# Per-head root refinement moved from GpSimd to VectorE, and the differential-head VectorE order rearranged

A Trainium2 kernel in raw Bass, reviewed for correctness before it was run.

## The reference

~~~python
import math
import jax, jax.numpy as jnp
from jax import lax
import numpy as np
D_MODEL = 2048
BATCH = 1
SEQ = 512
DEPTH = 1
HEAD_DIM = 128
MIX_WIDTH = D_MODEL
N_RET_HEADS = MIX_WIDTH // HEAD_DIM // 2
N_DIFF_HEADS = MIX_WIDTH // HEAD_DIM // 2
RET_DK = HEAD_DIM
RET_DV = HEAD_DIM
RET_WIDTH = N_RET_HEADS * RET_DV
DIFF_DQK = HEAD_DIM // 2
DIFF_DV = HEAD_DIM
DIFF_WIDTH = N_DIFF_HEADS * DIFF_DV
D_FF = 4 * D_MODEL
RET_CHUNK = 128
Q_BLOCK = 128
ROPE_THETA = 500000.0
RET_THETA = 10000.0
DIFF_ROT_DIM = DIFF_DQK // 4
NORM_EPS = 1e-6
GN_EPS = 1e-5
IN_SPLITS = (RET_WIDTH, RET_WIDTH, RET_WIDTH, RET_WIDTH,
             N_DIFF_HEADS * 2 * DIFF_DQK, N_DIFF_HEADS * 2 * DIFF_DQK, DIFF_WIDTH)
IN_WIDTH = sum(IN_SPLITS)
kernel_name = "hybrid_retention_diffattn_block"
def lambda_init(layer_idx):
    return 0.8 - 0.6 * math.exp(-0.3 * layer_idx)
def rms_norm(x, w, eps=NORM_EPS):
    xf = x.astype(jnp.float32)
    y = xf * lax.rsqrt(jnp.mean(xf * xf, axis=-1, keepdims=True) + eps)
    return (y * w.astype(jnp.float32)).astype(x.dtype)
def modulate(h, shift, scale):
    return h * (1.0 + scale[:, None, :]) + shift[:, None, :]
def rotary(x, rot_dim, base):
    T = x.shape[-2]
    pos = jnp.arange(T, dtype=jnp.float32)
    inv = base ** (-jnp.arange(0, rot_dim, 2, dtype=jnp.float32) / rot_dim)
    ang = pos[:, None] * inv[None, :]
    cos = jnp.cos(ang).astype(x.dtype)
    sin = jnp.sin(ang).astype(x.dtype)
    half = rot_dim // 2
    x1 = x[..., :half]
    x2 = x[..., half:rot_dim]
    return jnp.concatenate([x1 * cos - x2 * sin, x2 * cos + x1 * sin, x[..., rot_dim:]], axis=-1)
def retention_chunkwise(q, k, v, log_gamma):
    B, H, T, dk = q.shape
    dv = v.shape[-1]
    C = RET_CHUNK
    NC = T // C
    idx = jnp.arange(C, dtype=jnp.float32)
    rel = idx[:, None] - idx[None, :]
    lg = log_gamma[:, None, None]
    decay = jnp.where(rel[None] >= 0, jnp.exp(jnp.maximum(rel, 0.0)[None] * lg), 0.0)
    xi = jnp.exp((idx + 1.0)[None, :] * log_gamma[:, None])
    zeta = jnp.exp((C - 1.0 - idx)[None, :] * log_gamma[:, None])
    chunk_decay = jnp.exp(C * log_gamma)
    def to_chunks(t):
        return t.reshape(B, H, NC, C, t.shape[-1]).transpose(2, 0, 1, 3, 4)
    def step(S, inp):
        qc, kc, vc = inp
        inner = jnp.einsum('bhid,bhjd->bhij', qc, kc) * decay[None]
        o = jnp.einsum('bhij,bhjv->bhiv', inner, vc)
        o = o + jnp.einsum('bhid,bhdv->bhiv', qc, S) * xi[None, :, :, None]
        S = S * chunk_decay[None, :, None, None] + jnp.einsum(
            'bhjd,bhjv->bhdv', kc * zeta[None, :, :, None], vc)
        return S, o
    S0 = jnp.zeros((B, H, dk, dv), jnp.float32)
    _, o = lax.scan(step, S0, (to_chunks(q), to_chunks(k), to_chunks(v)))
    return o.transpose(1, 2, 0, 3, 4).reshape(B, H, T, dv)
def diff_attention(q, k, v, lam):
    T = q.shape[3]
    nb = T // Q_BLOCK
    scale = DIFF_DQK ** -0.5
    kpos = jnp.arange(T)
    def block(i):
        qb = lax.dynamic_slice_in_dim(q, i * Q_BLOCK, Q_BLOCK, axis=3)
        s = jnp.einsum('bhcqd,bhckd->bhcqk', qb, k) * scale
        qpos = i * Q_BLOCK + jnp.arange(Q_BLOCK)
        mask = kpos[None, :] <= qpos[:, None]
        s = jnp.where(mask, s, -jnp.inf)
        p = jax.nn.softmax(s, axis=-1)
        a = p[:, :, 0] - lam * p[:, :, 1]
        return jnp.einsum('bhqk,bhkd->bhqd', a, v)
    o = lax.map(block, jnp.arange(nb))
    B, H = q.shape[0], q.shape[1]
    return o.transpose(1, 2, 0, 3, 4).reshape(B, H, T, v.shape[-1])
def setup_inputs(seed: int = 0) -> dict:
    key = jax.random.key(seed)
    ks = jax.random.split(key, 18)
    f32 = jnp.float32
    x = jax.random.normal(ks[0], (BATCH, SEQ, D_MODEL), f32)
    c = jax.random.normal(ks[1], (BATCH, D_MODEL), f32)
    w_ada = jax.random.normal(ks[2], (DEPTH, D_MODEL, 6 * D_MODEL), f32) * (0.5 * D_MODEL ** -0.5)
    b_ada = jax.random.normal(ks[3], (DEPTH, 6 * D_MODEL), f32) * 0.02
    norm1_w = 1.0 + 0.05 * jax.random.normal(ks[4], (DEPTH, D_MODEL), f32)
    norm2_w = 1.0 + 0.05 * jax.random.normal(ks[5], (DEPTH, D_MODEL), f32)
    w_in = jax.random.normal(ks[6], (DEPTH, D_MODEL, IN_WIDTH), f32) * D_MODEL ** -0.5
    ret_gn_w = 1.0 + 0.05 * jax.random.normal(ks[7], (DEPTH, RET_WIDTH), f32)
    diff_lq1 = 0.1 * jax.random.normal(ks[8], (DEPTH, DIFF_DQK), f32)
    diff_lk1 = 0.1 * jax.random.normal(ks[9], (DEPTH, DIFF_DQK), f32)
    diff_lq2 = 0.1 * jax.random.normal(ks[10], (DEPTH, DIFF_DQK), f32)
    diff_lk2 = 0.1 * jax.random.normal(ks[11], (DEPTH, DIFF_DQK), f32)
    diff_subln_w = 1.0 + 0.05 * jax.random.normal(ks[12], (DEPTH, DIFF_WIDTH), f32)
    w_out = jax.random.normal(ks[13], (DEPTH, MIX_WIDTH, D_MODEL), f32) * MIX_WIDTH ** -0.5
    w_mlp1 = jax.random.normal(ks[14], (DEPTH, D_MODEL, D_FF), f32) * D_MODEL ** -0.5
    w_mlp2 = jax.random.normal(ks[15], (DEPTH, D_FF, D_MODEL), f32) * D_FF ** -0.5
    final_norm_w = 1.0 + 0.05 * jax.random.normal(ks[16], (D_MODEL,), f32)
    return {"x": x, "c": c, "w_ada": w_ada, "b_ada": b_ada, "norm1_w": norm1_w,
            "norm2_w": norm2_w, "w_in": w_in, "ret_gn_w": ret_gn_w,
            "diff_lq1": diff_lq1, "diff_lk1": diff_lk1, "diff_lq2": diff_lq2,
            "diff_lk2": diff_lk2, "diff_subln_w": diff_subln_w, "w_out": w_out,
            "w_mlp1": w_mlp1, "w_mlp2": w_mlp2, "final_norm_w": final_norm_w}
def reference(x, c, w_ada, b_ada, norm1_w, norm2_w, w_in, ret_gn_w, diff_lq1, diff_lk1,
              diff_lq2, diff_lk2, diff_subln_w, w_out, w_mlp1, w_mlp2, final_norm_w):
    B, T, _ = x.shape
    f32 = jnp.float32
    log_gamma = jnp.log(1.0 - 2.0 ** (-5.0 - jnp.arange(N_RET_HEADS, dtype=f32)))
    split_pts = list(np.cumsum(IN_SPLITS)[:-1])
    silu_c = jax.nn.silu(c)
    for l in range(DEPTH):
        mod = silu_c @ w_ada[l] + b_ada[l]
        sh1, sc1, g1, sh2, sc2, g2 = jnp.split(mod, 6, axis=-1)
        h = modulate(rms_norm(x, norm1_w[l]), sh1, sc1)
        proj = h @ w_in[l]
        rq, rk, rv, rg, dq, dk, dv = jnp.split(proj, split_pts, axis=-1)
        def heads(t, d):
            return t.reshape(B, T, -1, d).transpose(0, 2, 1, 3).astype(f32)
        rq_h = rotary(heads(rq, RET_DK), RET_DK, RET_THETA)
        rk_h = rotary(heads(rk, RET_DK), RET_DK, RET_THETA) * (RET_DK ** -0.5)
        rv_h = heads(rv, RET_DV)
        y_ret = retention_chunkwise(rq_h, rk_h, rv_h, log_gamma)
        mu = jnp.mean(y_ret, axis=-1, keepdims=True)
        var = jnp.mean(jnp.square(y_ret - mu), axis=-1, keepdims=True)
        y_ret = (y_ret - mu) * lax.rsqrt(var + GN_EPS)
        y_ret = y_ret.transpose(0, 2, 1, 3).reshape(B, T, RET_WIDTH) * ret_gn_w[l].astype(f32)
        y_ret = y_ret * jax.nn.silu(rg.astype(f32))
        dq_h = dq.reshape(B, T, N_DIFF_HEADS, 2, DIFF_DQK).transpose(0, 2, 3, 1, 4).astype(f32)
        dk_h = dk.reshape(B, T, N_DIFF_HEADS, 2, DIFF_DQK).transpose(0, 2, 3, 1, 4).astype(f32)
        dq_h = rotary(dq_h, DIFF_ROT_DIM, ROPE_THETA)
        dk_h = rotary(dk_h, DIFF_ROT_DIM, ROPE_THETA)
        dv_h = heads(dv, DIFF_DV)
        lam_init = lambda_init(l)
        lam = (jnp.exp(jnp.sum(diff_lq1[l].astype(f32) * diff_lk1[l].astype(f32)))
               - jnp.exp(jnp.sum(diff_lq2[l].astype(f32) * diff_lk2[l].astype(f32)))
               + lam_init)
        y_dif = diff_attention(dq_h, dk_h, dv_h, lam)
        y_dif = y_dif * lax.rsqrt(jnp.mean(y_dif * y_dif, axis=-1, keepdims=True) + GN_EPS)
        y_dif = y_dif.transpose(0, 2, 1, 3).reshape(B, T, DIFF_WIDTH)
        y_dif = y_dif * diff_subln_w[l].astype(f32) * (1.0 - lam_init)
        mixed = jnp.concatenate([y_ret, y_dif], axis=-1).astype(x.dtype) @ w_out[l]
        x = x + g1[:, None, :] * mixed
        h2 = modulate(rms_norm(x, norm2_w[l]), sh2, sc2)
        mlp = jnp.square(jax.nn.relu(h2 @ w_mlp1[l])) @ w_mlp2[l]
        x = x + g2[:, None, :] * mlp
    return rms_norm(x, final_norm_w)
_drawn_inputs = setup_inputs
def setup_inputs(seed=0):
    import zlib
    import numpy as np
    out = dict(_drawn_inputs(seed))
    spreads = {}
    factors = {'norm1_w': 3.733,
     'ret_gn_w': 8.0,
     'diff_lq1': 5.977,
     'diff_lk1': 64.0,
     'diff_lq2': 64.0,
     'diff_subln_w': 32.2,
     'norm2_w': 8.0,
     'diff_lk2': 8.0}
    for name, (base, spread) in spreads.items():
        noise = np.random.default_rng([zlib.crc32(name.encode()), seed]).standard_normal(out[name].shape)
        drawn = base * np.exp(spread * noise) if base else spread * noise
        out[name] = __import__('jax').numpy.asarray(drawn.astype(out[name].dtype))
    for name, factor in factors.items():
        out[name] = (out[name] * factor).astype(out[name].dtype)
    return out
~~~

## The kernel before

This version passed the check below.

Parts that the change does not touch are left out, as marked.

~~~python
from contextlib import ExitStack
import numpy as np
import concourse.bass as bass
from concourse import mybir
F32 = mybir.dt.float32
F32R = mybir.dt.float32r
BF16 = mybir.dt.bfloat16
ALU = mybir.AluOpType
ACT = mybir.ActivationFunctionType
AX_X = mybir.AxisListType.X
P128 = 128
D = 2048
TOK = 512
KT = D // P128
TB = TOK // P128
HD = 128
NRET = 8
NDIF = 8
DQK = HD // 2
FF = 4 * D
HALF = D // 2
NORM_EPS = 1e-6
GN_EPS = 1e-5
LAM_INIT = 0.8 - 0.6
QK_SCALE = float(DQK) ** -0.5
SQUARE_TOP = 1.8446e19
MEAN_TOP = 2.658e36
FLOOR = -3.0e38
LN_SCALE = 2.0 ** -64
BLOCKS = 8
CHUNK = BLOCKS * P128
NRAW = 4
NW = 2
NADA = 4
NADA_1 = 6
MLP_GROUPS = FF // P128 // BLOCKS
EARLY = 4
FIRST = KT
C_DIF = FIRST + 6 * EARLY + 8 * (NRET - 1 - EARLY)
C_OUT = C_DIF + 6 * NDIF
C_MLP = C_OUT + 2 * KT
PER_GROUP = 4 * BLOCKS
N_CHUNKS = C_MLP + PER_GROUP * MLP_GROUPS
A_RET = 4 * KT
N_ADA = 12 * KT
# ... lines 46 to 51 left out
ADA_LAST = (0, 1, 1, 2, 0, 0)
COLS_6, COLS_8, COLS_LAST = sum(ADA_6), sum(ADA_8), sum(ADA_LAST)
C_LOOP = EARLY * COLS_6
C_LAST = C_LOOP + (NRET - 1 - EARLY) * COLS_8
C_GATE2 = C_LAST + COLS_LAST
assert C_GATE2 == 3 * KT
K_GROUPS = ((0,),) + tuple((k, k + 1) for k in range(1, KT - 1, 2)) + ((KT - 1,),)
GROUP_OF = {k: g for g, ks in enumerate(K_GROUPS) for k in ks}
WHOLE = tuple(range(1, KT, 2))
SPLIT = tuple(k for k in range(KT) if k not in WHOLE)
Y_SPLITS = ((2, 3, 4), (5, 6, 7), (8, 9), (10, 11, 12), (13, 14), (), (15,))
STRIP = [0, 512, 896, 1152]
STRIPS = 1280
ROWS = [0, 128, 384, 768]
V_B1, V_B, V_N1, V_N2, V_FIN, V_HEAD = 0, 32, 96, 112, 128, 144
N_VEC = 160
class Count:
    def __init__(self, base, *terms):
        self.base, self.terms = base, terms
    def __add__(self, n):
        return Count(self.base + n, *self.terms)
    def value(self, per=1, add=0):
        total = self.base // per + add
        for factor, register in self.terms:
# ... lines 76 to 99 left out
def block_kernel(nc, x_t, c, ada, weights, vecs, lams, rot, decay, ident_in, mask_in, out):
    with ExitStack() as ctx:
        def sb(name, shape, dt=F32):
            return ctx.enter_context(nc.sbuf_tensor(name, shape, dt))
        def sem(name):
            return ctx.enter_context(nc.semaphore(name))
# ... lines 106 to 110 left out
        act_lo = act_lo_at.enter_context(nc.sbuf_tensor("act_lo", [P128, KT, TOK], F32R))
# ... lines 112 to 134 left out
        def in_turn(*groups):
            made = []
            for i, group in enumerate(groups):
                stack = ctx if i == len(groups) - 1 else ExitStack()
                made += [stack.enter_context(nc.sbuf_tensor(name, shape, dt)) for name, shape, dt in group]
# ... lines 140 to 156 left out
        def sbh(name, shape, dt=F32):
            return heads.enter_context(nc.sbuf_tensor(name, shape, dt))
# ... lines 159 to 192 left out
        bank = [ctx.enter_context(nc.psum_tensor(f"bank{i}", [P128, TOK], F32)) for i in range(8)]
# ... lines 194 to 302 left out
        def _(pe):
            def split_products(pairs, s):
                w = w_place(s)
                pe.wait_ge(hi_ready, made(s))
                for i, acc, hi, lo, first, _, ready in pairs:
                    if ready is not None:
                        pe.wait_ge(*ready)
                    stationary = w_hi[:, w, i * P128:(i + 1) * P128]
# ... lines 311 to 316 left out
            def tile_chunk(s, b, half):
                split_products([(i, bank[b], act_hi[:, 8 * half + i], act_lo[:, 8 * half + i],
                                 half == 0 and i == 0, half == 1 and i == BLOCKS - 1, None)
                                for i in range(BLOCKS)], s)
            def first_chunk(k):
# ... lines 322 to 330 left out
            def quad_chunk(s, j, ready0):
                split_products([(i, bank[i % 4], act_hi[:, 2 * j + i // 4], act_lo[:, 2 * j + i // 4],
                                 j == 0 and i < 4, j == 7 and i >= 4,
                                 (act_ready, ready0 + 2 * j + i // 4 + 1) if i % 4 == 0 else None)
                                for i in range(BLOCKS)], s)
# ... lines 336 to 409 left out
            def project(h, s0, slots, stage):
                for j in range(slots):
                    late = j == 0 and stage is ret_stage
                    if j in stage and not late:
                        stage[j](h - 1)
                    if j % 2 == 0:
                        pe.wait_ge((q_read, k_read, v_ready, gate_ready)[j // 2], h)
                    tile_chunk(s0 + j, j // 2, j % 2)
                    if late:
                        if isinstance(h, int) and h == 1:
                            pe.wait_ge(gate_ready, 1 + EARLY)
                        stage[j](h - 1)
# ... lines 422 to 440 left out
            for j in range(8):
                if j in dif_stage:
                    dif_stage[j](NRET + NDIF - 1)
                if j == 0:
                    for s, n in ((q_read, 16), (k_read, 16), (v_ready, 16), (gate_ready, NRET)):
                        pe.wait_ge(s, n)
                quad_chunk(Count(C_OUT + j), j, KT)
            with pe.Fori(1, 4) as g:
                for t in range(4):
                    pe.wait_ge(bank_free[t], g)
                    for half in range(2):
                        tile_chunk(Count(C_OUT + 2 * t + half, (8, g)), t, half)
            token_scale(2)
            def up_tile(g, t, q, s):
# ... lines 455 to 499 left out
        def _(act):
            def round_w(s):
                r, w = s.place(NRAW), w_place(s)
                act.wait_ge(raw_landed[r], 16 * s.value(NRAW, 1))
                before = w_before(s)
                if before is not None:
                    act.wait_ge(chunk_done, before)
                nc.scalar.activation(w_hi[:, w], raw[:, r], ACT.Copy).then_inc(hi_ready, 1)
# ... lines 508 to 510 left out
            def modulated_hi(n, k):
                act.wait_ge(hf_ready, KT * n + k + 1)
                shift = mod1[:, k, 1:2] if n == 0 else modr[:, 1, k:k + 1]
                if n == 0 and k in WHOLE:
                    nc.scalar.activation(xy[:, k], hf[:, k % 2], ACT.Identity, bias=shift).then_inc(h_ready, 1)
                nc.scalar.activation(act_hi[:, k], hf[:, k % 2], ACT.Identity, bias=shift).then_inc(act_hi_ready, 1)
# ... lines 517 to 522 left out
            def take_gate(h, source, s_end):
                act.wait_ge(chunk_done, s_end.value())
                to = xy[:, NRET + h] if isinstance(h, int) else xy[:, bass.ds(h + NRET, 1)].squeeze(1)
                nc.scalar.activation(to, source[:], ACT.Silu).then_inc(gate_ready, 1)
            def take_v(h, s_end):
# ... lines 528 to 542 left out
            def take_o(hp):
                act.wait_ge(o_done, hp + 1)
                nc.scalar.activation(sq_hi, ps_a[:], ACT.Square, scale=0.5)
                nc.scalar.activation(sq_head, ps_a[:], ACT.Square, scale=0.5).then_inc(sq_head_ready, 1)
                if not isinstance(hp, int) or hp >= 1:
                    act.wait_ge(y_part_ready, hp)
                nc.scalar.activation(o_sb, ps_a[:], ACT.Copy).then_inc(o_ready, 1)
# ... lines 550 to 559 left out
            def rough_root(hp):
                act.wait_ge(half_ready, 2)
                act.wait_ge(ve_ready, hp + 1)
                nc.scalar.activation(rs0, ve, ACT.Ln, scale=LN_SCALE).then_inc(ln_ready, 1)
                act.wait_ge(ln_ready, hp + 1)
                nc.scalar.activation(rs0, rs0, ACT.Exp, scale=-0.5, bias=ln_shift[:, 0:1]).then_inc(rs0_ready, 1)
            def softmax(hp, blocks, ready, done):
                act.wait_ge(ready, hp - NRET + 1)
# ... lines 568 to 636 left out
            def split_y(k):
# ... lines 638 to 641 left out
                nc.scalar.activation(act_hi[:, k], xy[:, k], ACT.Copy).then_inc(act_hi_ready, 1)
            take_v(NRET + NDIF - 1, Count(C_OUT))
            split_y(0)
            split_y(1)
            for j in range(8):
                if j < 7:
                    round_w(Count(C_OUT + j + 1))
                    if j == 6:
                        round_w(Count(C_OUT + 8))
                    for k in Y_SPLITS[j]:
                        split_y(k)
                if j in dif_stage:
                    dif_stage[j](NRET + NDIF - 1)
            round_w(Count(C_OUT + 9))
            for m in range(4):
                square_x(KT + m, (bank_free[m % 4], m // 4 + 1))
            for g in range(1, 4):
                for t in range(4):
                    for half in range(2 if (g, t) != (1, 0) else 1):
                        round_w(Count(C_OUT + 8 * g + 2 * t + half + (1 if (g, t) != (1, 0) else 2)))
                    m = 4 * g + t
                    square_x(KT + m, (bank_free[m % 4], m // 4 + 1))
# ... lines 664 to 671 left out
            def take_u(g, i, t, s_end):
                n = 8 * g + i
                act.wait_ge(chunk_done, s_end.value())
                if not isinstance(n, int) or n >= 2:
                    act.wait_ge(u_ready, n - 1)
                nc.scalar.activation(relu[:, t % 2], bank[t][:], ACT.Relu).then_inc(relu_ready, 1)
# ... lines 678 to 713 left out
        def _(dve):
            def rest_w(s):
                r, w = s.place(NRAW), w_place(s)
                dve.wait_ge(hi_ready, made(s))
                nc.vector.tensor_tensor(w_lo[:, w], raw[:, r], w_hi[:, w].bitcast(F32), ALU.subtract).then_inc(lo_ready, 1)
            def dot_ada(a, to):
# ... lines 720 to 722 left out
                nc.vector.tensor_tensor_reduce(ada_at(r), ada_at(r), silu_c[:, half * HALF:(half + 1) * HALF],
                                               1.0, 0.0, ALU.mult, ALU.add, to).then_inc(dot_done, 1)
            def dots1(k, e):
                dot_ada(Count(4 * k + e), part1[:, k, e // 2, e % 2:e % 2 + 1])
            def modulation1(g):
                ks = slice(K_GROUPS[g][0], K_GROUPS[g][-1] + 1)
                n = len(K_GROUPS[g])
                dve.wait_ge(dot_done, 4 * ks.stop)
                nc.vector.tensor_tensor(sum1[:, 0:n], part1[:, ks, :, 0], part1[:, ks, :, 1], ALU.add).then_inc(mod_summed, 1)
                dve.wait_ge(mod_summed, g + 1)
                bias = vec[:, V_B1 + 2 * ks.start:V_B1 + 2 * ks.stop].rearrange("p (a b) -> p a b", b=2)
                nc.vector.tensor_tensor(mod1[:, ks], sum1[:, 0:n], bias, ALU.add).then_inc(mod_ready, 1)
                dve.wait_ge(mod_ready, g + 1)
                nc.vector.scalar_tensor_tensor(amul[:, 0, ks], mod1[:, ks, 0], 1.0,
                                               vec[:, V_N1 + ks.start:V_N1 + ks.stop], ALU.add, ALU.mult)\
                    .then_inc(scale_ready, 1)
            def token_mean(n):
                dve.wait_ge(mean_done, n)
                nc.vector.tensor_scalar(tok_v[:], ps_a[:, 0:TB], NORM_EPS, None, ALU.add).then_inc(tok_v_ready, 1)
            def normed(n, k):
                dve.wait_ge(scale_ready, GROUP_OF[k] + 1 if n == 0 else len(K_GROUPS) + 1)
                dve.wait_ge(r_all_ready, n + 1)
                if k >= 2 and n == 0 and k in WHOLE:
                    dve.wait_ge(act_hi_ready, k - 1)
                elif k >= 2:
                    dve.wait_ge(act_ready, 2 * KT + k - 1 if n else SPLIT.index(k - 2) + 1)
                nc.vector.scalar_tensor_tensor(hf[:, k % 2], xy[:, k], amul[:, n, k:k + 1], r_all, ALU.mult, ALU.mult)\
                    .then_inc(hf_ready, 1)
            def modulated_rest(n, k):
                shift = mod1[:, k, 1:2] if n == 0 else modr[:, 1, k:k + 1]
                dve.wait_ge(act_hi_ready, 2 * KT * n + k + 1)
                nc.vector.scalar_tensor_tensor(act_lo[:, k], hf[:, k % 2], shift, act_hi[:, k].bitcast(F32),
                                               ALU.add, ALU.subtract).then_inc(act_ready, 1)
            def whole_rest(k):
                dve.wait_ge(h_ready, WHOLE.index(k) + 1)
                dve.wait_ge(act_hi_ready, k + 1)
                nc.vector.tensor_tensor(act_lo[:, k], xy[:, k], act_hi[:, k].bitcast(F32), ALU.subtract).then_inc(act_ready, 1)
            def sum_square(m):
                dve.wait_ge(sq_ready, m + 1)
                if m % KT:
                    dve.wait_ge(ssq_ready, m)
                    nc.vector.tensor_tensor(ssq, ssq, square_at(m), ALU.add).then_inc(ssq_ready, 1)
                else:
                    nc.vector.tensor_copy(ssq, square_at(m)).then_inc(ssq_ready, 1)
            def rotate(h, src, s_end, read, is_k, dif):
                n = 2 * h + is_k
                dve.wait_ge(chunk_done, s_end.value())
                if is_k:
                    dve.wait_ge(q_ready, h + 1)
                if not isinstance(h, int) or h > 0:
                    dve.wait_ge(v_turned, h)
                    if not is_k:
                        dve.wait_ge(k_ready, h)
                dve.wait_ge(rot_landed, 64 if dif else 32)
                cos, sin = rot_sb[:, 0], rot_sb[:, 1]
                nc.vector.tensor_tensor(rot_a, src[:], cos, ALU.mult)
                if dif:
                    nc.vector.stream_shuffle(rot_b, src[:], [(i + 8) % 16 if i < 16 else i for i in range(32)])\
                        .then_inc(read, 1)
                    dve.wait_ge(read, h + 1)
                    nc.vector.tensor_tensor(rot_b, rot_b, sin, ALU.mult).then_inc(turned, 1)
                    dve.wait_ge(turned, n - 2 * NRET + 1)
                else:
                    nc.vector.tensor_tensor(rot_b[0:64], src[64:128], sin[64:128], ALU.mult)
                    nc.vector.tensor_tensor(rot_b[64:128], src[0:64], sin[0:64], ALU.mult).then_inc(read, 1)
                    dve.wait_ge(read, h + 1)
                nc.vector.tensor_tensor(rot_a, rot_a, rot_b, ALU.add).then_inc(rotated, 1)
            def rotate_q(h, s_end, dif):
                rotate(h, bank[0], s_end, q_read, 0, dif)
            def rotate_k(h, s_end, dif):
                rotate(h, bank[1], s_end, k_read, 1, dif)
            def decay_strips(hp):
                dve.wait_ge(scores_done, hp + 1)
                dve.wait_ge(decay_landed, 16 * hp + 16)
                for jb, (acc, at) in enumerate([(ps_a, 0), (ps_b, 0), (ps_c, 0), (ps_c, 256)]):
                    n = TOK - jb * P128
                    op = nc.vector.tensor_tensor(strips[:, STRIP[jb]:STRIP[jb] + n], acc[:, at:at + n],
                                                 decay_sb[:, 0:n], ALU.mult)
                op.then_inc(strips_ready, 1)
            def rest_v(hp):
                dve.wait_ge(v_hi_ready, hp + 1)
                nc.vector.tensor_tensor(v_lo[:], bank[2][:], v_hi[:].bitcast(F32), ALU.subtract).then_inc(v_ready, 1)
            def means_of_v(hp):
                dve.wait_ge(v_turned, hp + 1)
                nc.vector.reduce_sum(v_sum[:], ps_d[:].rearrange("p (a b) -> p a b", a=TB), AX_X).then_inc(v_summed, 1)
                dve.wait_ge(v_summed, hp + 1)
                nc.vector.tensor_scalar(v_mean[:], v_sum[:], -1.0 / HD, None, ALU.mult).then_inc(v_mean_ready, 1)
            def var_eps(hp):
                dve.wait_ge(var_done, hp + 1)
                nc.vector.tensor_scalar(ve, ps_c[:], 4.0, GN_EPS, ALU.mult, ALU.add).then_inc(ve_ready, 1)
            def finish_ret(hp):
                dve.wait_ge(rs_ready, hp + 1)
                dve.wait_ge(gate_ready, hp + 1)
                if isinstance(hp, int):
                    weight, to, gate = vec[:, V_HEAD + hp:V_HEAD + hp + 1], xy[:, hp], xy[:, NRET + hp]
                else:
                    weight = vec[:, bass.ds(hp + V_HEAD, 1)]
                    to, gate = xy[:, bass.ds(hp, 1)].squeeze(1), xy[:, bass.ds(hp + NRET, 1)].squeeze(1)
                nc.vector.scalar_tensor_tensor(to, o_sb, weight, rs1, ALU.mult, ALU.mult).then_inc(y_part_ready, 1)
                dve.wait_ge(y_part_ready, hp + 1)
                nc.vector.tensor_tensor(to, to, gate, ALU.mult).then_inc(y_ret_ready, 1)
            def clamp_o(hp):
                dve.wait_ge(o_done, hp + 1)
                nc.vector.tensor_scalar(o_sb, ps_a[:], SQUARE_TOP, -SQUARE_TOP, ALU.min, ALU.max).then_inc(o_ready, 1)
            def finish_dif(hp):
                dve.wait_ge(rs_ready, hp + 1)
                nc.vector.scalar_tensor_tensor(rs1, ve, MEAN_TOP, rs1, ALU.is_lt, ALU.mult).then_inc(root_gated, 1)
                dve.wait_ge(root_gated, hp - NRET + 1)
                weight = vec[:, V_HEAD + hp:V_HEAD + hp + 1] if isinstance(hp, int) else vec[:, bass.ds(hp + V_HEAD, 1)]
                to = xy[:, hp] if isinstance(hp, int) else xy[:, bass.ds(hp, 1)].squeeze(1)
                nc.vector.scalar_tensor_tensor(to, o_sb, weight, rs1, ALU.mult, ALU.mult).then_inc(y_dif_ready, 1)
            def row_tops(hp, blocks, scores, found, ready):
                dve.wait_ge(scores, hp + 1 if scores is scores_done else hp - NRET + 1)
                nc.vector.memset(scores_seen[:], 1.0)
                dve.wait_ge(setup_ready, 2)
                for ib, banks, at in blocks:
                    n = (ib + 1) * P128
                    for comp, acc in enumerate(banks):
                        op = nc.vector.tensor_tensor_reduce(acc[:, at:at + n], acc[:, at:at + n], mask[:, TOK - n:], 1.0, FLOOR,
                                                            ALU.add, ALU.max, top[:, 4 * comp + ib:4 * comp + ib + 1])
                op.then_inc(found, 1)
                dve.wait_ge(found, hp - NRET + 1)
                first = blocks[-1][0]
                cols = [t[:].rearrange("p (a b) -> p a b", a=2)[:, :, first:first + 2] for t in (ntop, top)]
                nc.vector.tensor_scalar(cols[0], cols[1], -QK_SCALE, None, ALU.mult).then_inc(ready, 1)
            def tops1(hp):
                row_tops(hp, [(3, (ps_a, ps_b), 0), (2, (ps_c, ps_d), 0)], scores_done, top_ready, ntop_ready)
            def tops2(hp):
                row_tops(hp, [(1, (ps_a, ps_b), 0), (0, (ps_a, ps_b), 256)], scores2_done, top2_ready, ntop2_ready)
            def factors(hp):
# ... lines 853 to 856 left out
                dve.wait_ge(lam_ready, 1)
                nc.vector.tensor_scalar(r_first[:], rtotal[:, 4:8], neg_lam[:, 0:1], None, ALU.mult).then_inc(r_first_ready, 1)
            def combine(hp):
                dve.wait_ge(second_ready, hp - NRET + 1)
                for ib in range(TB):
                    cols = slice(ROWS[ib], ROWS[ib] + (ib + 1) * P128)
                    op = nc.vector.scalar_tensor_tensor(prob[:, 0, cols], prob[:, 0, cols], rtotal[:, ib:ib + 1],
                                                        prob[:, 1, cols], ALU.mult, ALU.add)
                op.then_inc(diff_ready, 1)
            def diff_strips(hp):
# ... lines 867 to 873 left out
            def modulation_sum(n, col, width, dots):
                dve.wait_ge(dot_done, dots)
                nc.vector.tensor_tensor(sumr[:, 0:width], partr[:, 0:width, 0], partr[:, 0:width, 1], ALU.add)\
                    .then_inc(modr_summed, 1)
                dve.wait_ge(modr_summed, n)
                flat = modr[:].rearrange("p a b -> p (a b)")
                to = flat[:, bass.ds(col, width)] if not isinstance(col, int) else flat[:, col:col + width]
                bias = vec[:, bass.ds(col + V_B, width)] if not isinstance(col, int) else vec[:, V_B + col:V_B + col + width]
                nc.vector.tensor_tensor(to, sumr[:, 0:width], bias, ALU.add).then_inc(modr_ready, 1)
            def head_ret(h, s0, slots, dif=False):
                part = 0
                for j in range(len(slots)):
                    if j == 1:
                        means_of_v(h - 1)
                    rest_w(s0 + (j + 1))
                    if j == 0:
                        rest_v(h - 1)
                    if j == 1:
                        if not isinstance(h, int) or h > 1:
                            finish_ret(h - 2)
                    if j == 2:
                        rotate_q(h, s0 + 2, dif)
                    if j == 4:
                        var_eps(h - 1)
                        rotate_k(h, s0 + 4, dif)
                    for _ in range(slots[j]):
                        modulation_rest(ada_phase(h) + 2 * part, part)
                        part += 1
                    if j == 0:
                        decay_strips(h - 1)
                first, end = ada_phase(h), ada_phase(h) + 2 * sum(slots)
                col = COLS_8 * h + (C_LOOP - COLS_8 * (EARLY + 1)) if not isinstance(h, int) else (first.base - A_RET) // 2
                modulation_sum(h, col, sum(slots), end.value())
            def head_dif(h, s0):
                for j in range(6):
                    if j == 3:
                        diff_strips(h - 1)
                    rest_w(s0 + (j + 1))
                    if j == 0:
                        tops1(h - 1)
                        rest_v(h - 1)
                    if j == 1:
                        tops2(h - 1)
                        if isinstance(h, int) and h == NRET + 1:
                            finish_ret(h - 2)
                        else:
                            finish_dif(h - 2)
                        factors(h - 1)
                    if j == 2:
                        combine(h - 1)
                        rotate_q(h, s0 + 2, True)
                    if j == 4:
                        clamp_o(h - 1)
                        rotate_k(h, s0 + 4, True)
                    if j == 5:
                        var_eps(h - 1)
            nc.vector.memset(ones[:], 1.0).then_inc(const_ready, 1)
            nc.vector.memset(inv_d[:], 1.0 / D).then_inc(const_ready, 1)
            dve.wait_ge(const_ready, 1)
            nc.vector.tensor_scalar(inv_hd[:], ones[:], 1.0 / HD, None, ALU.mult).then_inc(const_ready, 1)
            for m in range(KT):
                sum_square(m)
            dve.wait_ge(ident_landed, 16)
            nc.vector.tensor_copy(ident_r[:], v_tok[:, 0]).then_inc(const_ready, 1)
            dve.wait_ge(vec_landed, 16)
            dve.wait_ge(silu_ready, 1)
            dots1(0, 0)
            token_mean(1)
            dots1(0, 1)
            dots1(0, 2)
            dots1(0, 3)
            modulation1(0)
            for g, ks in enumerate(K_GROUPS):
# ... lines 947 to 954 left out
                for k in ks:
                    if k in SPLIT:
                        rest_w(Count(k))
                for k, e in dots[2:]:
                    dots1(k, e)
# ... lines 960 to 965 left out
                if g == 4:
                    dve.wait_ge(lam_landed, 16)
                    for e in range(2):
                        op = nc.vector.tensor_tensor_reduce(lam_prod[:, e], lam_in[:, 2 * e], lam_in[:, 2 * e + 1], 1.0, 0.0,
                                                            ALU.mult, ALU.add, lam_sum[:, e:e + 1])
                    op.then_inc(lam_dotted, 1)
                    dif_w = vec[:, V_HEAD + NRET:V_HEAD + NRET + NDIF]
                    nc.vector.tensor_scalar(dif_w, dif_w, 1.0 - LAM_INIT, None, ALU.mult).then_inc(setup_ready, 1)
            rest_w(Count(FIRST))
            dve.wait_ge(lam_exped, 1)
            nc.vector.tensor_scalar(neg_lam[:], lam_exp[:, 1:2], lam_exp[:, 0:1], LAM_INIT, ALU.subtract, ALU.subtract)\
                .then_inc(lam_ready, 1)
            for k in WHOLE:
                whole_rest(k)
            rotate_q(0, Count(FIRST), False)
            rotate_k(0, Count(FIRST), False)
            for h in range(1, EARLY + 1):
                head_ret(h, Count(FIRST + 6 * (h - 1)), ADA_6)
            with dve.Fori(EARLY + 1, NRET) as h:
                head_ret(h, Count(C_DIF - 8 * NRET, (8, h)), ADA_8)
            head_ret(NRET, Count(C_DIF), ADA_LAST, dif=True)
            dve.wait_ge(modr_ready, NRET)
            nc.vector.scalar_tensor_tensor(amul[:, 1], modr[:, 2], 1.0, vec[:, V_N2:V_N2 + KT], ALU.add, ALU.mult)\
                .then_inc(scale_ready, 1)
            head_dif(NRET + 1, Count(C_DIF + 6))
            with dve.Fori(0, 3) as i:
                for e in range(2):
                    head_dif(2 * i + (NRET + 2 + e), Count(C_DIF + 12 + 6 * e, (12, i)))
            def split_y(k):
                dve.wait_ge(act_hi_ready, KT + k + 1)
                nc.vector.tensor_tensor(act_lo[:, k], xy[:, k], act_hi[:, k].bitcast(F32), ALU.subtract).then_inc(act_ready, 1)
            rest_v(NRET + NDIF - 1)
            split_y(0)
            split_y(1)
            hp = NRET + NDIF - 1
            for j in range(8):
                if j < 7:
                    rest_w(Count(C_OUT + j + 1))
                if j == 0:
                    tops1(hp)
                if j == 1:
                    tops2(hp)
                    finish_dif(hp - 1)
                    factors(hp)
                if j == 2:
                    combine(hp)
                if j == 3:
                    diff_strips(hp)
                if j == 4:
                    clamp_o(hp)
                if j == 5:
                    var_eps(hp)
                if j == 6:
                    finish_dif(hp)
                if j < 7:
                    if j == 6:
                        rest_w(Count(C_OUT + 8))
                    for k in Y_SPLITS[j]:
                        split_y(k)
            def residual(part, m, t, s_end):
                dve.wait_ge(chunk_done, s_end.value())
                if isinstance(m, int):
                    to, gate_col = xy[:, m], modr[:, part, m:m + 1]
                else:
                    to, gate_col = xy[:, bass.ds(m, 1)].squeeze(1), modr[:, part, bass.ds(m, 1)]
                nc.vector.scalar_tensor_tensor(to, bank[t][:], gate_col, to, ALU.mult, ALU.add).then_inc(bank_free[t], 1)
            def residual_out(m, s_end):
                dve.wait_ge(x_landed[m // 2], 32)
                residual(0, m, m % 4, s_end)
            for m in range(4):
                residual_out(m, Count(C_OUT + 8))
                if m == 0:
                    rest_w(Count(C_OUT + 9))
                sum_square(KT + m)
            for g in range(1, 4):
                for t in range(4):
                    for half in range(2 if (g, t) != (1, 0) else 1):
                        rest_w(Count(C_OUT + 8 * g + 2 * t + half + (1 if (g, t) != (1, 0) else 2)))
                    m = 4 * g + t
                    residual_out(m, Count(C_OUT + 2 * m + 2))
                    sum_square(KT + m)
                    if m in (8, 12):
# ... lines 1048 to 1058 left out
            for j in range(8):
                if j < 7:
                    for k in range(2 * j + 2, 2 * j + 4):
                        normed(1, k)
                    for k in range(2 * j + 2, 2 * j + 4):
                        modulated_rest(1, k)
                rest_w(Count(C_MLP + j + 1))
            def rest_u(g, i, t):
                n = 8 * g + i
                dve.wait_ge(relu_ready, n + 1)
                nc.vector.tensor_tensor(usq[:, t % 2], relu[:, t % 2], relu[:, t % 2], ALU.mult).then_inc(usq_ready, 1)
                dve.wait_ge(usq_ready, n + 1)
                dve.wait_ge(u_hi_ready, n + 1)
                nc.vector.tensor_tensor(u_lo[:, i], usq[:, t % 2], u_hi[:, i].bitcast(F32), ALU.subtract).then_inc(u_ready, 1)
            def up_quad(g, q, s0):
                for t in range(4):
                    for half in range(2):
                        rest_w(s0 + (2 * t + half + 1))
                    rest_u(g, 4 * q + t, t)
            def down_group(s0):
                with dve.Fori(0, 4) as q:
                    for t in range(4):
                        done = Count(s0.base + t + 1, *s0.terms, (4, q))
                        rest_w(done)
                        residual(3, 4 * q + t, t, done)
            for t in range(4):
# ... lines 1085 to 1100 left out
            for m in range(KT):
                if m < KT - 1:
                    rest_w(Count(s0 + 17 + m))
                residual(3, m, m % 4, Count(s0 + 17 + m))
                if m >= 1:
                    take_tile(m - 1)
                sum_square(2 * KT + m)
            take_tile(KT - 1)
            token_mean(3)
            dve.wait_ge(tok_r_ready, 3)
            dve.wait_ge(tile_ready, KT)
            for tb in range(3):
                tile = rows_out[:, tb]
                nc.vector.tensor_scalar(tile, tile, tok_r[:, tb:tb + 1], None, ALU.mult).then_inc(scaled_v, 1)
        @block.gpsimd
        def _(pool):
            def token_root(n):
                pool.wait_ge(tok_v_ready, n)
                nc.gpsimd.tensor_tensor(tok_r[:], tok_v[:], minus_half[:], ALU.pow).then_inc(tok_r_ready, 1)
            def rest_rotated(n, to_hi, to_lo, ready):
                pool.wait_ge(rotated_hi, n)
                nc.gpsimd.tensor_tensor(to_lo[:], rot_a, to_hi[:].bitcast(F32), ALU.subtract).then_inc(ready, 1)
            def rest_q(h):
                rest_rotated(2 * h + 1, q_hi, q_lo, q_ready)
            def rest_k(h):
                rest_rotated(2 * h + 2, k_hi, k_lo, k_ready)
            def square_rest(hp):
                pool.wait_ge(sq_head_ready, hp + 1)
                nc.gpsimd.tensor_tensor(sq_lo, sq_head, sq_hi.bitcast(F32), ALU.subtract).then_inc(sq_lo_ready, 1)
            def refine_root(hp):
                pool.wait_ge(rs0_ready, hp + 1)
                nc.gpsimd.tensor_tensor(rs1, ve, rs0, ALU.mult).then_inc(newton, 1)
                pool.wait_ge(newton, 3 * hp + 1)
                nc.gpsimd.tensor_tensor(rs1, rs1, rs0, ALU.mult).then_inc(newton, 1)
                pool.wait_ge(newton, 3 * hp + 2)
                nc.gpsimd.tensor_scalar(rs1, rs1, -0.5, 1.5, ALU.mult, ALU.add).then_inc(newton, 1)
                pool.wait_ge(newton, 3 * hp + 3)
                nc.gpsimd.tensor_tensor(rs1, rs1, rs0, ALU.mult).then_inc(rs_ready, 1)
            nc.gpsimd.memset(ln_shift[:], 0.5 * float(np.log(LN_SCALE))).then_inc(half_ready, 1)
            nc.gpsimd.memset(minus_half[:], -0.5).then_inc(half_ready, 1)
            pool.wait_ge(half_ready, 2)
            token_root(1)
            rest_q(0)
            rest_k(0)
            for h in range(1, NRET + 1):
                rest_q(h)
                square_rest(h - 1)
                rest_k(h)
                refine_root(h - 1)
            for h in range(NRET + 1, NRET + NDIF):
                rest_q(h)
                square_rest(h - 1)
                rest_k(h)
                refine_root(h - 1)
            square_rest(NRET + NDIF - 1)
            refine_root(NRET + NDIF - 1)
            token_root(2)
            token_root(3)
def blocks_of(w):
    k, m = w.shape
    return w.reshape(k // P128, P128, m // P128, P128).transpose(0, 2, 1, 3)
def tile_chunks(blocks, ms):
    n_k = blocks.shape[0]
    b = blocks[:, ms].reshape(n_k // BLOCKS, BLOCKS, len(ms), P128, P128)
    return b.transpose(2, 0, 3, 1, 4).reshape(-1, P128, CHUNK)
def first_chunks(blocks, ms):
    return blocks[:, ms].transpose(0, 2, 1, 3).reshape(-1, P128, CHUNK)
def quad_chunks(blocks, ms):
    b = blocks[:, ms].reshape(8, 2, 4, P128, P128)
    return b.transpose(0, 3, 1, 2, 4).reshape(-1, P128, CHUNK)
def weight_chunks(w_in, w_out, w1, w2):
    b_in, b_out, b_up, b_down = (blocks_of(w) for w in (w_in, w_out, w1, w2))
    first = [0, NRET, 2 * NRET] + [3 * NRET + h for h in range(EARLY + 1)]
    order = [[h, NRET + h, 2 * NRET + h] + ([3 * NRET + h] if h > EARLY else []) for h in range(1, NRET)]
    order += [[4 * NRET + d, 4 * NRET + NDIF + d, 4 * NRET + 2 * NDIF + d] for d in range(NDIF)]
    parts = [first_chunks(b_in, first)] + [tile_chunks(b_in, ms) for ms in order]
    parts += [quad_chunks(b_out, [0, 1, 2, 3]), tile_chunks(b_out, list(range(4, KT)))]
    for g in range(MLP_GROUPS):
        ms = list(range(BLOCKS * g, BLOCKS * g + BLOCKS))
        parts += [quad_chunks(b_up, ms[:4]), tile_chunks(b_up, ms[4:])] if g == 0 else [tile_chunks(b_up, ms)]
# ... lines 1181 to 1195 left out
def rotary_tables():
# ... lines 1197 to 1201 left out
    out[0, 0] = np.tile(np.cos(ang), (2, 1))
# ... lines 1203 to 1207 left out
    for at in (0, DQK):
        out[1, 0, at:at + rot_dim] = np.tile(np.cos(ang), (2, 1))
# ... lines 1210 to 1216 left out
def kernel(x, c, w_ada, b_ada, norm1_w, norm2_w, w_in, ret_gn_w, diff_lq1, diff_lk1, diff_lq2, diff_lk2,
# ... lines 1218 to 1235 left out
    aps = [nc.dram_tensor(name, a.shape, mybir.dt.from_np(a.dtype), kind="ExternalInput").ap()
           for name, a in arrays.items()]
    out = nc.dram_tensor("out", (TOK, D), F32, kind="ExternalOutput").ap()
# ... lines 1239 to 1242 left out
~~~

## The change

The Newton step that sharpens the rough inverse square root of each head's variance moves from four GpSimd instructions to three fused VectorE instructions. VectorE consumes the result anyway, so this removes one cross-engine hop per head. In the differential heads the score maxima now go ahead of the weight-remainder subtraction, so that softmax can start earlier. The normalisation of the head before moves from slot 1 to slot 3, where VectorE is off the softmax critical path.

~~~diff
--- before.py
+++ after.py
@@ -809,9 +809,17 @@
                 nc.vector.tensor_scalar(v_mean[:], v_sum[:], -1.0 / HD, None, ALU.mult).then_inc(v_mean_ready, 1)
             def var_eps(hp):
                 dve.wait_ge(var_done, hp + 1)
                 nc.vector.tensor_scalar(ve, ps_c[:], 4.0, GN_EPS, ALU.mult, ALU.add).then_inc(ve_ready, 1)
+            def refine_root(hp):
+                dve.wait_ge(rs0_ready, hp + 1)
+                nc.vector.scalar_tensor_tensor(rs1, ve, -0.5, rs0, ALU.mult, ALU.mult).then_inc(newton, 1)
+                dve.wait_ge(newton, 2 * hp + 1)
+                nc.vector.tensor_tensor(rs1, rs1, rs0, ALU.mult).then_inc(newton, 1)
+                dve.wait_ge(newton, 2 * hp + 2)
+                nc.vector.scalar_tensor_tensor(rs1, rs1, 1.5, rs0, ALU.add, ALU.mult).then_inc(rs_ready, 1)
             def finish_ret(hp):
+                refine_root(hp)
                 dve.wait_ge(rs_ready, hp + 1)
                 dve.wait_ge(gate_ready, hp + 1)
                 if isinstance(hp, int):
                     weight, to, gate = vec[:, V_HEAD + hp:V_HEAD + hp + 1], xy[:, hp], xy[:, NRET + hp]
@@ -824,8 +832,9 @@
             def clamp_o(hp):
                 dve.wait_ge(o_done, hp + 1)
                 nc.vector.tensor_scalar(o_sb, ps_a[:], SQUARE_TOP, -SQUARE_TOP, ALU.min, ALU.max).then_inc(o_ready, 1)
             def finish_dif(hp):
+                refine_root(hp)
                 dve.wait_ge(rs_ready, hp + 1)
                 nc.vector.scalar_tensor_tensor(rs1, ve, MEAN_TOP, rs1, ALU.is_lt, ALU.mult).then_inc(root_gated, 1)
                 dve.wait_ge(root_gated, hp - NRET + 1)
                 weight = vec[:, V_HEAD + hp:V_HEAD + hp + 1] if isinstance(hp, int) else vec[:, bass.ds(hp + V_HEAD, 1)]
@@ -905,20 +914,22 @@
                 col = COLS_8 * h + (C_LOOP - COLS_8 * (EARLY + 1)) if not isinstance(h, int) else (first.base - A_RET) // 2
                 modulation_sum(h, col, sum(slots), end.value())
             def head_dif(h, s0):
                 for j in range(6):
+                    if j == 0:
+                        tops1(h - 1)
+                    if j == 1:
+                        tops2(h - 1)
                     if j == 3:
                         diff_strips(h - 1)
                     rest_w(s0 + (j + 1))
+                    if j == 3 and not (isinstance(h, int) and h == NRET + 1):
+                        finish_dif(h - 2)
                     if j == 0:
-                        tops1(h - 1)
                         rest_v(h - 1)
                     if j == 1:
-                        tops2(h - 1)
                         if isinstance(h, int) and h == NRET + 1:
                             finish_ret(h - 2)
-                        else:
-                            finish_dif(h - 2)
                         factors(h - 1)
                     if j == 2:
                         combine(h - 1)
                         rotate_q(h, s0 + 2, True)
@@ -998,20 +1009,21 @@
             split_y(0)
             split_y(1)
             hp = NRET + NDIF - 1
             for j in range(8):
-                if j < 7:
-                    rest_w(Count(C_OUT + j + 1))
                 if j == 0:
                     tops1(hp)
                 if j == 1:
                     tops2(hp)
-                    finish_dif(hp - 1)
+                if j < 7:
+                    rest_w(Count(C_OUT + j + 1))
+                if j == 1:
                     factors(hp)
                 if j == 2:
                     combine(hp)
                 if j == 3:
                     diff_strips(hp)
+                    finish_dif(hp - 1)
                 if j == 4:
                     clamp_o(hp)
                 if j == 5:
                     var_eps(hp)
@@ -1126,17 +1138,8 @@
                 rest_rotated(2 * h + 2, k_hi, k_lo, k_ready)
             def square_rest(hp):
                 pool.wait_ge(sq_head_ready, hp + 1)
                 nc.gpsimd.tensor_tensor(sq_lo, sq_head, sq_hi.bitcast(F32), ALU.subtract).then_inc(sq_lo_ready, 1)
-            def refine_root(hp):
-                pool.wait_ge(rs0_ready, hp + 1)
-                nc.gpsimd.tensor_tensor(rs1, ve, rs0, ALU.mult).then_inc(newton, 1)
-                pool.wait_ge(newton, 3 * hp + 1)
-                nc.gpsimd.tensor_tensor(rs1, rs1, rs0, ALU.mult).then_inc(newton, 1)
-                pool.wait_ge(newton, 3 * hp + 2)
-                nc.gpsimd.tensor_scalar(rs1, rs1, -0.5, 1.5, ALU.mult, ALU.add).then_inc(newton, 1)
-                pool.wait_ge(newton, 3 * hp + 3)
-                nc.gpsimd.tensor_tensor(rs1, rs1, rs0, ALU.mult).then_inc(rs_ready, 1)
             nc.gpsimd.memset(ln_shift[:], 0.5 * float(np.log(LN_SCALE))).then_inc(half_ready, 1)
             nc.gpsimd.memset(minus_half[:], -0.5).then_inc(half_ready, 1)
             pool.wait_ge(half_ready, 2)
             token_root(1)
@@ -1145,16 +1148,13 @@
             for h in range(1, NRET + 1):
                 rest_q(h)
                 square_rest(h - 1)
                 rest_k(h)
-                refine_root(h - 1)
             for h in range(NRET + 1, NRET + NDIF):
                 rest_q(h)
                 square_rest(h - 1)
                 rest_k(h)
-                refine_root(h - 1)
             square_rest(NRET + NDIF - 1)
-            refine_root(NRET + NDIF - 1)
             token_root(2)
             token_root(3)
 def blocks_of(w):
     k, m = w.shape
~~~

## The check

The check is the build for the chip, then a run in the instruction-level simulator with its race detector on. The run must end, and the outputs must be finite and agree with the reference within bounds. The ways it can end:

A. it passes
B. a data race: two accesses to the same memory (SBUF, PSUM or DRAM) that nothing orders, a PSUM bank conflict among them
C. a semaphore race: a wait that different increments can meet, or an increment or clear that is not ordered with a wait and can change what the wait sees
D. deadlock or hang: instructions wait on each other for ever, whether the build finds the cycle, the simulator stops, or the run times out
E. NaN or inf turns up in an output or on the way
F. wrong values: finite, but they differ from the reference by more than the check allows
G. a read of memory that was never written or still holds another tile's data, or an access out of bounds
H. the build refuses the kernel: no space, an operand or instruction that the hardware rules do not allow, or a check of the builder such as low-precision accumulation
I. the chip stops the program with an error

## The review, before the run

**Newton counts.** `refine_root(hp)` runs only inside `finish_ret` and `finish_dif`.
- `finish_ret(0..6)` comes from `head_ret(2..8)`, and `finish_ret(7)` from `head_dif(9)`.
- `finish_dif(8..13)` comes from `head_dif(10..15)`. The tail does 14 at j=3 and 15 at j=6.
- That is hp 0..15, once each and in order, with two `newton` increments per head. The waits `2 * hp + 1` and `2 * hp + 2` therefore match; hp=8 waits for 17 and 18 after 16.
- `rs_ready` gets one increment per head. One engine makes all of these increments, so no wait is ambiguous.
- Inside loops hp is an expression. `16 * hp + 16` and `n = 2 * h + is_k` already use such products.

**RAW and WAR on `ve`, `rs0`, `rs1`, `o_sb`.**
- The wait on `rs0_ready` orders the reads of `rs0`. Through ACT's wait on `ve_ready` it also orders VectorE's own write of `ve`.
- Each in-place step on `rs1` waits for the step before.
- ACT overwrites `rs0` for hp+1 only after `ve_ready`, from `var_eps(hp+1)`. That follows `finish_*(hp)` on VectorE: j=1 before j=4 in ret, j=3 before j=5 in dif, j=3 before j=5 in the tail.
- `clamp_o(h-1)` at j=4 still follows the read of `o_sb` at j=3.

**Order lost on GpSimd.** The old `refine_root(hp)` made GpSimd wait, through `rs0_ready`, until PE had read `sq_lo(hp)`. Now `square_rest(hp+1)` waits only for `sq_head_ready`.
- That signal follows `o_done` for hp+1. PE issues that o after the variance product of hp, which belongs to the previous head slot, so `sq_lo` stays ordered.
- `sq_hi` and `sq_head` are covered by the same chain, since PE must take `sq_lo` first.
- `q_lo` and `k_lo` depend on `rotated_hi`, which never went through the refinement.

**Storage sharing.** The allocation lines are left out, so `rs0` or `ve` could share bytes with another scratch slice.
- Most sharings are excluded because the old ret heads already overlapped them. `rotate_k` runs while `ve` is live, `decay_strips(h-1)` precedes `finish_ret(h-2)`, and `take_o` squares before its `y_part_ready` wait.
- The exception is `sq_lo` sharing with `rs0` or `ve`. The old GpSimd program ran `refine_root(hp)` ahead of `square_rest(hp + 1)`; the new one has no `refine_root`. Nothing shown suggests that sharing.

**Deadlock from moving `tops1` and `tops2`.**
- `tops1(h-1)` now precedes `rest_w(s0+1)`. PE runs `stage[j](h-1)` before `tile_chunk(s0+j)`, so scores in stage 0 need only chunks through s0-1. The remainder of s0 itself was made in the previous head's j=5.
- `tops2` precedes `rest_w(s0+2)`, with s0+1 already made. Second scores in stage 1 or 2 are reachable; stage 3 would hang. Slot 2 holds `combine` and slot 3 `diff_strips`, so the second scores should sit in stage 1 or 2.
- ACT's `round_w(s0+2)` needs a free weight slot and a landed raw chunk, neither of which waits on the delayed remainder.

**Deadlock from moving `finish_dif`.**
- `rs0_ready` was already needed, indirectly, at the earlier point, so waiting later is safe.
- In the tail, `split_y(14)` is in `Y_SPLITS[4]`, after `finish_dif(14)` at j=3 on VectorE.
- ACT reaches its j=4 splits only after its own earlier stages, which `diff_strips(15)` may need. `quad_chunk` 7 is the first to use k=14.
- `finish_dif(15)` stays at j=6, before `split_y(15)`.

**Numerics and build.** (ve·-0.5·rs0)·rs0, then (·+1.5)·rs0, is the same Newton step, and -0.5 is exact. `scalar_tensor_tensor` with immediates is used elsewhere. All operands span the full partitions in SBUF. The `MEAN_TOP` gate is unchanged, so no new overflow path appears.

**Least trusted.** The hidden scratch layout of `sq_lo`, `rs0` and `ve`, then the PE stage that issues the second scores.

A 0.78, B 0.08, C 0.01, D 0.07, E 0.01, F 0.02, G 0.01, H 0.015, I 0.005

Forecast: A

## The result

The version failed with a data race.

~~~text
RaceCondition: Single-core race (core 0)
WRITE(o_sb) without proper synchronization with prior op READ(o_sb) which is DVE instruction #753, but this WRITE is only synchronized with DVE instructions through #752.
Prior Instruction I-8092 : DVE TensorScalarPtr out=[dt.float32@xy_set:R[DVE_tmp_8090][[8192, 128], [1, 512]]] in=[dt.float32@o_sb_set:[[512, 128], [1, 512]], dt.float32@vec_set:R[DVE_tmp_8097][[160, 128], [1, 1]], dt.float32@rs1_set:[[512, 128], [1, 512]]] op0=AluOpType.mult reverse0=False op1=AluOpType.mult reverse1=False apply_transpose=False is_tensor_scalar_addr=False is_scalar_tensor_tensor=True is_tensor_tensor_scan=False negate_second_output=False  update:S[y_dif_ready]++1
Current Instruction I-8104 : DVE TensorScalarPtr wait:S[o_done]>=R[DVE_tmp_7991] out=[dt.float32@o_sb_set:[[512, 128], [1, 512]]] in=[dt.float32@bank4_set:[[512, 128], [1, 512]], 18446000000000000000, -18446000000000000000] op0=AluOpType.min reverse0=False op1=AluOpType.max reverse1=False apply_transpose=False is_tensor_scalar_addr=False is_scalar_tensor_tensor=False is_tensor_tensor_scan=False negate_second_output=False  update:S[o_ready]++1
~~~

## The repair

A later version passed the same check. Against the failing version:

~~~diff
--- before.py
+++ after.py
@@ -825,18 +825,20 @@
                     weight, to, gate = vec[:, V_HEAD + hp:V_HEAD + hp + 1], xy[:, hp], xy[:, NRET + hp]
                 else:
                     weight = vec[:, bass.ds(hp + V_HEAD, 1)]
                     to, gate = xy[:, bass.ds(hp, 1)].squeeze(1), xy[:, bass.ds(hp + NRET, 1)].squeeze(1)
                 nc.vector.scalar_tensor_tensor(to, o_sb, weight, rs1, ALU.mult, ALU.mult).then_inc(y_part_ready, 1)
                 dve.wait_ge(y_part_ready, hp + 1)
                 nc.vector.tensor_tensor(to, to, gate, ALU.mult).then_inc(y_ret_ready, 1)
             def clamp_o(hp):
                 dve.wait_ge(o_done, hp + 1)
+                if not isinstance(hp, int) or hp > NRET:
+                    dve.wait_ge(y_dif_ready, hp - NRET)
                 nc.vector.tensor_scalar(o_sb, ps_a[:], SQUARE_TOP, -SQUARE_TOP, ALU.min, ALU.max).then_inc(o_ready, 1)
             def finish_dif(hp):
                 refine_root(hp)
                 dve.wait_ge(rs_ready, hp + 1)
                 nc.vector.scalar_tensor_tensor(rs1, ve, MEAN_TOP, rs1, ALU.is_lt, ALU.mult).then_inc(root_gated, 1)
                 dve.wait_ge(root_gated, hp - NRET + 1)
                 weight = vec[:, V_HEAD + hp:V_HEAD + hp + 1] if isinstance(hp, int) else vec[:, bass.ds(hp + V_HEAD, 1)]
                 to = xy[:, hp] if isinstance(hp, int) else xy[:, bass.ds(hp, 1)].squeeze(1)
                 nc.vector.scalar_tensor_tensor(to, o_sb, weight, rs1, ALU.mult, ALU.mult).then_inc(y_dif_ready, 1)
~~~

## Why

The race lies between two VectorE instructions. The last line of `finish_dif` reads `o_sb` and ends in `.then_inc(y_dif_ready, 1)`. `clamp_o` then overwrites `o_sb` for the next head, with `dve.wait_ge(o_done, hp + 1)` as its only wait.

The change put these two close together. At j=3, `head_dif` now runs `diff_strips(h - 1)`, `rest_w`, then `finish_dif(h - 2)`. At j=4 it runs `rest_w`, then `clamp_o(h - 1)`. No printed VectorE line between the read and the overwrite waits for the read to finish.
- `rest_w` waits on `hi_ready`, which ACT raises in `round_w`. Its printed waits there are on raw data and on `chunk_done`.
- `o_done` comes from PE's output product for the same head. That product needs the strips from `diff_strips(h - 1)`, which now stands before `finish_dif(h - 2)` in VectorE's stream. Waiting on `o_done` therefore proves VectorE finished through `diff_strips`, not through the later read.

The numbers in the message fit. Inside `finish_dif`, the final instruction follows `dve.wait_ge(root_gated, hp - NRET + 1)`. VectorE therefore knows that the gating instruction just before it is complete. If instructions are numbered in stream order, that gate is #752 and the read of `o_sb` is #753. Nothing later raises the known point to 753 before `clamp_o` writes.

Before the change, `finish_dif(h - 2)` ran at j=1, ahead of `factors`, `combine` and `diff_strips`. The same `o_done` then came after VectorE work issued later than the read, so it covered the read without anyone naming it. The PE lines and the body of `diff_strips` are left out, so this link is inferred. The earlier version passing and this one failing support it.

Both instructions in the message use register-held addresses or counts, so the pair belongs to the `Fori` over `head_dif`. The first head that runs both calls is h=10, with `finish_dif(8)` and `clamp_o(9)`. The message does not say which trip it caught. The tail has the same order: `finish_dif(hp - 1)` at j=3, then `clamp_o(hp)` at j=4. Its `split_y(14)` comes only after that `clamp_o`. The failing run does not show the tail reached.

The repair adds `dve.wait_ge(y_dif_ready, hp - NRET)` to `clamp_o`. `finish_dif(8)` makes the first increment, so `clamp_o(9)` waits for 1 and `clamp_o(15)` waits for 7, which `finish_dif(14)` supplies. Each increment comes earlier in VectorE's own stream, so the wait cannot hang.

The guard skips static hp = 8. There the earlier reader is `finish_ret(7)`, which itself waits on `y_part_ready` after its read. The wait is a real ordering edge on the reading instruction, not a way to hide the report. The repair diff consists of these two lines only, and the repaired version passed.

Moving `refine_root` to VectorE and hoisting `tops1` and `tops2` do not make this pair. Putting `finish_dif` back ahead of `diff_strips` should also restore the edge (not run).

## On a chip

Nothing shown establishes harm on a chip. The Trainium skill's VectorE page measures stale data for a read after a write between consecutive Vector instructions, and says one intervening Vector instruction removes it. Here the order is a write after a read with `rest_w` in between, so probably only the checker objects, but this case is not measured there.

## The review in hindsight

The step that went wrong is "`clamp_o(h-1)` at j=4 still follows the read of `o_sb` at j=3." It assumed that program order on one engine counts as ordering, and never asked which wait proves the read finished.

The printed code answers that. `clamp_o` waits only on `o_done`, and no printed VectorE line waits on `y_dif_ready`. Asking what `o_done` now proves leads to `diff_strips(h - 1)`, which the change leaves ahead of `finish_dif(h - 2)`. The kernel's own habit was a warning: `finish_ret` waits on `y_part_ready`, and the second and third Newton steps wait on `newton`, all on the same engine.

The order given for `rs0` ("j=3 before j=5 in dif"), if taken for VectorE's own overwrite of `ve`, would rest on program order too. There the `root_gated` wait happens to cover the last read of `ve`. The tail was checked for `split_y` but not for `o_sb`.

The review gave B 0.08, but for a hidden sharing of `sq_lo` with `rs0` or `ve`, which is not this fault.

## What to carry to other kernels

When an instruction moves later on its own engine, list every buffer it reads and find the next writer of each, even on the same engine. Then name the wait that proves the read complete; order in the stream did not satisfy this check. A semaphore from another engine covers this engine's work only up to the instruction that fed it, so a move past that feeding instruction can silently drop the edge.
